# A change to a kernel

A Trainium2 kernel in Tile. Each change is traced through the code before it is run; then its result is given, and at the end why.

## The inputs

From the reference program:

~~~python
D_MODEL = 2048
BATCH = 1
SEQ = 256
DEPTH = 1
GRID_W = 64
N_MEM = 256
HEAD_DIM = 128
NA_HEADS = 8
NA_WIN_ROWS = 8
NA_WIN_COLS = 16
SG_GROUPS = 4
SG_CHUNK = 128
MEM_HEADS = 4
D_NA = NA_HEADS * HEAD_DIM
D_SG = SG_GROUPS * HEAD_DIM
D_MEM = MEM_HEADS * HEAD_DIM
D_MIX = D_NA + D_SG + D_MEM
D_IN = 3 * D_NA + 2 * D_SG + D_MEM
D_FF = 5632
EPS = 1e-6
NEG_INF = -1e30
kernel_name = "hybrid_natten_gmlp_memxattn_macaron"
_drawn_inputs = setup_inputs
def setup_inputs(seed: int = 0) -> dict:
    key = jax.random.key(seed)
    ks = jax.random.split(key, 32)
    L = DEPTH
    def nrm(k, shape, scale):
        return jax.random.normal(k, shape, jnp.float32) * scale
    def gain(k, shape):
        return 1.0 + 0.05 * jax.random.normal(k, shape, jnp.float32)
    return {
        "x": nrm(ks[0], (BATCH, SEQ, D_MODEL), 1.0),
        "mem": nrm(ks[1], (BATCH, N_MEM, D_MODEL), 1.0),
        "ffn1_norm_pre": gain(ks[2], (L, D_MODEL)),
        "ffn1_w_gate_up": nrm(ks[3], (L, D_MODEL, 2 * D_FF), D_MODEL ** -0.5),
        "ffn1_w_down": nrm(ks[4], (L, D_FF, D_MODEL), D_FF ** -0.5),
        "ffn1_norm_post": gain(ks[5], (L, D_MODEL)),
        "mix_norm_pre": gain(ks[6], (L, D_MODEL)),
        "mem_norm": gain(ks[7], (L, D_MODEL)),
        "w_in": nrm(ks[8], (L, D_MODEL, D_IN), D_MODEL ** -0.5),
        "w_mem_kv": nrm(ks[9], (L, D_MODEL, 2 * D_MEM), D_MODEL ** -0.5),
        "na_rpb": nrm(ks[10], (L, NA_HEADS, 2 * NA_WIN_ROWS - 1, 2 * NA_WIN_COLS - 1), 0.1),
        "sg_ln_gain": gain(ks[11], (L, SG_GROUPS, HEAD_DIM)),
        "sg_ln_bias": nrm(ks[12], (L, SG_GROUPS, HEAD_DIM), 0.02),
        "sg_w_spatial": nrm(ks[13], (L, SG_GROUPS, SG_CHUNK, SG_CHUNK), SG_CHUNK ** -0.5),
        "sg_b_spatial": nrm(ks[14], (L, SG_GROUPS, SG_CHUNK), 0.02),
        "out_norm_na": gain(ks[15], (L, D_NA)),
        "out_norm_sg": gain(ks[16], (L, D_SG)),
        "out_norm_mem": gain(ks[17], (L, D_MEM)),
        "w_out": nrm(ks[18], (L, D_MIX, D_MODEL), D_MIX ** -0.5),
        "mix_norm_post": gain(ks[19], (L, D_MODEL)),
        "ffn2_norm_pre": gain(ks[20], (L, D_MODEL)),
        "ffn2_w_gate_up": nrm(ks[21], (L, D_MODEL, 2 * D_FF), D_MODEL ** -0.5),
        "ffn2_w_down": nrm(ks[22], (L, D_FF, D_MODEL), D_FF ** -0.5),
        "ffn2_norm_post": gain(ks[23], (L, D_MODEL)),
        "final_norm": gain(ks[24], (L, D_MODEL)),
    }
def setup_inputs(seed=0):
    import zlib
    import numpy as np
    out = dict(_drawn_inputs(seed))
    spreads = {}
    factors = {'sg_ln_gain': 3.228,
     'sg_ln_bias': 8.0,
     'sg_b_spatial': 8.0,
     'out_norm_sg': 3.215,
     'out_norm_mem': 3.365,
     'ffn2_norm_post': 3.634}
    for name, (base, spread) in spreads.items():
        noise = np.random.default_rng([zlib.crc32(name.encode()), seed]).standard_normal(out[name].shape)
        drawn = base * np.exp(spread * noise) if base else spread * noise
        out[name] = __import__('jax').numpy.asarray(drawn.astype(out[name].dtype))
    for name, factor in factors.items():
        out[name] = (out[name] * factor).astype(out[name].dtype)
    return out
~~~

## The kernel

This version passes the check below.

~~~python
import bisect
from contextlib import ExitStack
import concourse.bass as bass
import concourse.tile as tile
from concourse import mybir
from concourse.masks import make_identity
from concourse._compat import with_exitstack
F32 = mybir.dt.float32
F32R = mybir.dt.float32r
AF = mybir.ActivationFunctionType
ALU = mybir.AluOpType
AX = mybir.AxisListType
ET = mybir.EngineType
P = 128
T = 256
NT = T // P
D = 2048
FF = 5632
CH = 512
KG = 4
EPS = 1e-6
WARM = 9
TURN = 16
NA_H = 8
SG_G = 4
MEM_H = 4
HD = 128
D_NA = NA_H * HD
D_SG = SG_G * HD
D_MEM = MEM_H * HD
SCALE = HD ** -0.5
GELU_A = 0.7978845608028654
GELU_B = GELU_A * 0.044715
C_F1, C_MIX, C_MEM, C_F2, C_OUT, C_BS, C_MH = 0, 16, 32, 48, 64, 80, 84
N_COLS = 88
@with_exitstack
def encoder_layer(ctx: ExitStack, tc: tile.TileContext, x, xt, mem, memt, f1_gu, f1_dn, f2_gu, f2_dn, w_in, w_kv, w_out,
                  cols, bias, ws_t, rows, out):
    nc = tc.nc
    PS = bass.MemoryType.PSUM
    const = ctx.enter_context(tc.tile_pool(name="const", bufs=1))
    res = ctx.enter_context(tc.tile_pool(name="res", bufs=1))
    actp = ctx.enter_context(tc.tile_pool(name="actp", bufs=8))
    wraw = ctx.enter_context(tc.tile_pool(name="wraw", bufs=3))
    wsp = ctx.enter_context(tc.tile_pool(name="wsp", bufs=4))
    tmp = ctx.enter_context(tc.tile_pool(name="tmp", bufs=7))
    rowp = ctx.enter_context(tc.tile_pool(name="rowp", bufs=1))
    small = ctx.enter_context(tc.tile_pool(name="small", bufs=4))
    scratch = ctx.enter_context(tc.tile_pool(name="scratch", bufs=2, space=bass.MemoryType.DRAM))
    psum = ctx.enter_context(tc.tile_pool(name="psum", bufs=8, space=PS))
    ctx.enter_context(tc.manual_schedule(engines={ET.PE, ET.SP}))
    ident = const.tile([P, P], F32, name="ident")
    make_identity(nc, ident)
    ones = const.tile([P, P], F32, name="ones")
    nc.gpsimd.memset(ones, 1.0)
    col = const.tile([P, N_COLS], F32, name="col")
    mhalf = col[:, C_MH:C_MH + 4]
    H = res.tile([P, NT, D], F32, name="H")
    nc.scalar.dma_start(out=col, in_=cols)
    warm = tmp.tile([P, CH], F32, name="warm", tag="junk", bufs=1)
    nc.scalar.activation(out=warm[:, 0:1], in_=ones[:, 0:1], func=AF.Tanh)
    warm_ps = psum.tile([P, CH], F32, name="warm_ps", tag="ps")
    for i in range(WARM):
        nc.tensor.matmul(warm_ps[:, 0:P], lhsT=ones, rhs=ones, start=True, stop=True)
    side = []
    step = [0]
    def later(delay, fn, makes=None, t=None):
        bisect.insort(side, (step[0] + delay, fn, makes, t), key=lambda e: e[0])
    def run_side(pair=None, t=None):
        n = sum(1 for e in side if e[0] <= step[0])
        if pair is not None:
            for i, e in enumerate(side):
                if e[2] is pair and (t is None or e[3] is None or e[3] == t):
                    n = max(n, i + 1)
        for _ in range(n):
            side.pop(0)[1]()
    def run_all():
        while side:
            side.pop(0)[1]()
    def rsqrt_mean(ss, n, k=1, mul=1.0):
        s = 1.0 / (mul * mul)
        v = small.tile([P, k], F32, name="rv", tag=f"rv{k}")
        nc.vector.tensor_scalar(out=v, in0=ss, scalar1=s / n, scalar2=s * EPS, op0=ALU.mult, op1=ALU.add)
        r = small.tile([P, k], F32, name="rr", tag=f"rsq{k}", bufs=8)
        nc.gpsimd.tensor_tensor(out=r, in0=v, in1=mhalf[:, 0:k], op=ALU.pow)
        return r
    def sum_cols(parts):
        s = small.tile([P, 1], F32, name="ssum")
        nc.vector.reduce_sum(out=s, in_=parts, axis=AX.X)
        return s
    def square_sums(srcs):
        parts = small.tile([P, len(srcs)], F32, name="ssp", tag=f"ssp{len(srcs)}")
        for i, s in enumerate(srcs):
            square(s, parts[:, i:i + 1])
        return parts
    def square(src, acc):
        junk = tmp.tile([P, CH], F32, name="junk", tag="junk", bufs=1)
        nc.scalar.activation(out=junk, in_=src, func=AF.Square, accum_out=acc)
    def act_pair(name):
        hi = actp.tile([P, KG, T], F32R, name=f"h_{name}", tag="ahi")
        lo = actp.tile([P, KG, T], F32R, name=f"l_{name}", tag="alo")
        return hi, lo
    def split_out(src, hi, lo, scale=None):
        if scale is None:
            nc.scalar.copy(out=hi, in_=src)
            nc.vector.tensor_tensor(out=lo, in0=src, in1=hi.bitcast(F32), op=ALU.subtract)
        else:
            nc.scalar.activation(out=hi, in_=src, func=AF.Copy, scale=scale)
            nc.vector.scalar_tensor_tensor(out=lo, in0=src, scalar=scale, in1=hi.bitcast(F32),
                                           op0=ALU.mult, op1=ALU.subtract)
    def transpose4(src, t, pair, gcol=None, eng=None):
        pt = psum.tile([P, KG, P], F32, name="pt", tag="ps")
        for j in range(KG):
            nc.tensor.transpose(out=pt[:, j, :], in_=src[:, j * P:(j + 1) * P], identity=ident)
        hi, lo = pair
        ts = slice(t * P, (t + 1) * P)
        if gcol is not None:
            v = tmp.tile([P, CH], F32, name="tg", tag="tmp").rearrange("p (j n) -> p j n", j=KG)
            if eng is nc.scalar:
                for j in range(KG):
                    nc.scalar.activation(out=v[:, j, :], in_=pt[:, j, :], func=AF.Copy,
                                         scale=col[:, gcol + j:gcol + j + 1])
            else:
                nc.vector.tensor_tensor(out=v, in0=pt, in1=col[:, gcol:gcol + KG].unsqueeze(2).to_broadcast([P, KG, P]),
                                        op=ALU.mult)
            pt = v
        split_out(pt, hi[:, :, ts], lo[:, :, ts])
    def turn(b, c, srcs, pair):
        B = P // KG
        for t in range(NT):
            nc.vector.transpose(out=b[:, t, :], in_=srcs[t])
        d = scratch.tile([P, NT, CH], F32, name="blkd", tag="blkd")
        nc.gpsimd.dma_start(out=d, in_=b)
        for q in range(KG):
            nc.gpsimd.dma_start(out=c[q * B:(q + 1) * B].rearrange("i t (a c) -> i t a c", a=KG),
                                in_=d[:, :, q * P:(q + 1) * P].rearrange("(a i) t c -> i t a c", a=KG))
        def split(t):
            v = c[:, t, :].rearrange("p (a k j) -> p k a j", a=KG, k=KG)
            hi, lo = [x[:, :, t * P:(t + 1) * P].rearrange("p k (a j) -> p k a j", a=KG) for x in pair]
            split_out(v, hi, lo)
        return split
    def load_T(src, q, pair, gcol, half, eng, r=None):
        hi, lo = pair
        raw = tmp.tile([P, CH], F32, name="rawT", tag="tmp").rearrange("p (j n) -> p j n", j=2)
        eng.dma_start(out=raw, in_=src[2 * q + half])
        for j in range(2):
            kt = 2 * half + j
            g = col[:, gcol + q * KG + kt:gcol + q * KG + kt + 1]
            if r is None:
                split_out(raw[:, j, :], hi[:, kt, :], lo[:, kt, :], g)
            else:
                nc.vector.scalar_tensor_tensor(out=raw[:, j, :], in0=raw[:, j, :], scalar=g, in1=r, op0=ALU.mult,
                                               op1=ALU.mult)
        if r is not None:
            split_out(raw, hi[:, 2 * half:2 * half + 2, :], lo[:, 2 * half:2 * half + 2, :])
    def load_unit(w, k0, nk, c0, fine=False):
        raw = wraw.tile([P, KG, CH], F32, name="raw", tag="raw")
        src = w[c0 // CH, k0 // KG][:, k0 % KG:k0 % KG + nk, :]
        for j in range(0, nk, 1 if fine else nk):
            e = j + 1 if fine else nk
            nc.sync.dma_start(out=raw[:, j:e, :], in_=src[:, j:e, :])
        got = []
        for j in range(0, nk, 2):
            hi = wsp.tile([P, 2, CH], F32R, name="whi", tag="whi")
            lo = wsp.tile([P, 2, CH], F32R, name="wlo", tag="wlo")
            for i in range(0, 2, 1 if fine else 2):
                a, b = slice(i, i + 1 if fine else 2), slice(j + i, j + i + 1 if fine else j + 2)
                nc.scalar.copy(out=hi[:, a, :], in_=raw[:, b, :])
                nc.vector.tensor_tensor(out=lo[:, a, :], in0=raw[:, b, :], in1=hi[:, a, :].bitcast(F32), op=ALU.subtract)
            got.append((hi, lo))
        return got
    def mm_unit(ps, t, pair, half, w, first, last):
        hi, lo = pair
        whi, wlo = w
        ts = slice(t * P, (t + 1) * P)
        for j in range(2):
            kt = 2 * half + j
            f, l = first and j == 0, last and j == 1
            nc.tensor.matmul(ps, lhsT=hi[:, kt, ts], rhs=whi[:, j, :], start=f, stop=False)
            nc.tensor.matmul(ps, lhsT=hi[:, kt, ts], rhs=wlo[:, j, :], start=False, stop=False)
            nc.tensor.matmul(ps, lhsT=lo[:, kt, ts], rhs=whi[:, j, :], start=False, stop=l)
    def gemm(pairs, w, k0, c0, skew_in=False, skew_out=False, feed=None, nk=KG, done=None):
        ps = [psum.tile([P, CH], F32, name=f"pg{t}", tag="ps") for t in range(NT)]
        n = 2 * len(pairs)
        units = []
        order = [(u, t) for u in range(n) for t in range(NT)]
        S = min(4, n)
        if skew_in:
            order = [(u, t) for t in range(NT) for u in range(S)] + [(u, t) for u, t in order if u >= S]
        if skew_out:
            order = [(u, t) for u, t in order if u < n - S] + [(u, t) for t in range(NT) for u in range(n - S, n)]
        for u, t in order:
            while len(units) <= u:
                if feed:
                    feed(len(units))
                units += load_unit(w, k0 + 2 * len(units), nk, c0, nk < KG and len(units) < 2)
            run_side(pairs[u // 2], t)
            mm_unit(ps[t], t, pairs[u // 2], u % 2, units[u], u == 0, u == n - 1)
            if done and u == n - 1:
                done(t, ps[t])
            step[0] += 1
            run_side()
        return ps
    def gemm_pair(pairs, w, k0, cols, done):
        ps = [[psum.tile([P, CH], F32, name=f"pg{t}", tag="ps") for t in range(NT)] for _ in cols]
        n = 2 * len(pairs)
        for us in (range(0, n - 2, 2), range(n - 2, n, 2)):
            for g, c0 in enumerate(cols):
                for u0 in us:
                    for u, unit in enumerate(load_unit(w, k0 + 2 * u0, KG, c0), u0):
                        for t in range(NT):
                            run_side(pairs[u // 2], t)
                            mm_unit(ps[g][t], t, pairs[u // 2], u % 2, unit, u == 0, u == n - 1)
                            if u == n - 1:
                                done(g, t, ps[g][t])
                            step[0] += 1
                            run_side()
    def gemm_T(pairs, w, c0, done):
        ps = [psum.tile([P, CH], F32, name=f"pT{h}", tag="ps")[:, 0:T] for h in range(4)]
        n = 2 * len(pairs)
        units = []
        order = [(u, h) for u in range(n - 2) for h in range(4)] + [(u, h) for h in range(4) for u in (n - 2, n - 1)]
        for i, (u, h) in enumerate(order):
            while len(units) <= u:
                units += load_unit(w, 2 * len(units), KG, c0)
            pair = pairs[u // 2]
            run_side(pair)
            hi, lo = pair
            whi, wlo = units[u]
            hs = slice(h * P, (h + 1) * P)
            for j in range(2):
                kt = 2 * (u % 2) + j
                f, l = u == 0 and j == 0, u == n - 1 and j == 1
                nc.tensor.matmul(ps[h], lhsT=whi[:, j, hs], rhs=hi[:, kt, :], start=f, stop=False)
                nc.tensor.matmul(ps[h], lhsT=whi[:, j, hs], rhs=lo[:, kt, :], start=False, stop=False)
                nc.tensor.matmul(ps[h], lhsT=wlo[:, j, hs], rhs=hi[:, kt, :], start=False, stop=l)
            if u == n - 1:
                done(h, ps[h])
            if i % 2:
                step[0] += 1
                run_side()
    def token_rows(name):
        return [res.tile([P, D], F32, name=f"{name}{t}", tag=f"F{t}") for t in range(NT)]
    def row_bcast(i, n=D, off=0, pool=None, tag="row", eng=None):
        g = (pool or rowp).tile([P, n], F32, name="grow", tag=tag)
        (eng or nc.scalar).dma_start(out=g, in_=rows[i:i + 1, off:off + n].to_broadcast([P, n]))
        return g
    def row_scale(src):
        return [rsqrt_mean(sum_cols(square_sums([src[:, t, q * CH:(q + 1) * CH] for q in range(4)])), D)
                for t in range(NT)]
    def ffn(trn, xT, w_gu, w_dn, F, on_last, feeds=None, beside_down=None):
        half_r, rr = [], []
        n_ch = FF // CH
        parts = [range(0, 4), range(4, 8), range(8, 11)]
        for ip, part in enumerate(parts):
            aT = []
            for c in part:
                feed_g, feed_u = feeds if c == 0 and feeds else (None, None)
                g = gemm(xT, w_gu, 0, c * CH, skew_in=(c == 0 and not feeds), feed=feed_g, nk=2 if feed_g else KG)
                u = None
                if feed_u:
                    u = gemm(xT, w_gu, 0, FF + c * CH, feed=feed_u)
                if c == 0:
                    for r in row_scale(H):
                        a = small.tile([P, 1], F32, name="half_r", bufs=4)
                        b = small.tile([P, 1], F32, name="rr2", bufs=4)
                        nc.vector.tensor_scalar_mul(a, r, 0.5)
                        nc.vector.tensor_tensor(out=b, in0=a, in1=r, op=ALU.mult)
                        half_r.append(a)
                        rr.append(b)
                s = []
                for t in range(NT):
                    th = tmp.tile([P, CH], F32, name="th", tag="tmp")
                    nc.scalar.activation(out=th, in_=g[t], func=AF.Tanh, scale=half_r[t])
                    nc.vector.scalar_tensor_tensor(out=th, in0=th, scalar=1.0, in1=g[t], op0=ALU.add, op1=ALU.mult)
                    s.append(th)
                u = u or gemm(xT, w_gu, 0, FF + c * CH)
                pair = act_pair("aT")
                for t in range(NT):
                    nc.vector.scalar_tensor_tensor(out=s[t], in0=s[t], scalar=rr[t], in1=u[t], op0=ALU.mult,
                                                   op1=ALU.mult)
                split = turn(*[trn.tile([P, NT, CH], F32, name=n, tag=n) for n in ("blk", "trn")], s, pair)
                for t in range(NT):
                    later(8 + t, lambda split=split, t=t: split(t), pair, t)
                aT.append(pair)
            last = ip == len(parts) - 1
            def done(oc, t, d):
                f = F[t][:, oc * CH:(oc + 1) * CH]
                def add():
                    nc.vector.tensor_tensor(out=f, in0=f, in1=d, op=ALU.add)
                if ip == 0:
                    nc.scalar.copy(out=f, in_=d)
                elif not last:
                    add()
                else:
                    on_last(oc, t, f, add)
            gemm_pair(aT, w_dn, part[0] * KG, (0, CH), done)
            if beside_down:
                beside_down(ip, 0)
                beside_down(ip, 1)
            for oc in (2, 3):
                gemm(aT, w_dn, part[0] * KG, oc * CH, skew_out=last and oc == 3,
                     done=lambda t, d, oc=oc: done(oc, t, d))
                if beside_down:
                    beside_down(ip, oc)
    class PostNorm:
        def __init__(self, row, mul, eng=None):
            self.g = row_bcast(row, eng=eng)
            self.mul = mul
            self.r, self.f = {}, {}
            self.parts = [small.tile([P, 4], F32, name="pp", tag="pp") for _ in range(NT)]
        def piece(self, oc, t, f, dst=None):
            square(f, self.parts[t][:, oc:oc + 1])
            self.f[t, oc] = f if dst is None else dst
            nc.vector.tensor_tensor(out=self.f[t, oc], in0=f, in1=self.g[:, oc * CH:(oc + 1) * CH], op=ALU.mult)
        def finish(self, t):
            self.factor(t)
            for q in range(4):
                self.update(t, q)
        def factor(self, t):
            self.r[t] = rsqrt_mean(sum_cols(self.parts[t]), D, mul=self.mul)
        def update(self, t, q):
            c = slice(q * CH, (q + 1) * CH)
            nc.vector.scalar_tensor_tensor(out=H[:, t, c], in0=self.f[t, q], scalar=self.r[t], in1=H[:, t, c],
                                           op0=ALU.mult, op1=ALU.add)
    F = token_rows("F")
    xT = [act_pair("xT") for _ in range(4)]
    def first_xT(u):
        load_T(xt, u // 2, xT[u // 2], C_F1, u % 2, nc.sync)
    def first_rows(u):
        if u in (2, 4):
            t = u // 2 - 1
            for q in range(4):
                c = slice(q * CH, (q + 1) * CH)
                nc.sync.dma_start(out=H[:, t, c], in_=x[t * P:(t + 1) * P, c])
        elif u == 6:
            post.append(PostNorm(0, 0.5, nc.sync))
    post = []
    memT = []
    r_mem = res.tile([P, T], F32, name="r_mem")
    def mem_rows():
        for t in range(NT):
            m = []
            for c in range(4):
                m.append(tmp.tile([P, CH], F32, name="memrow", tag="tmp"))
                nc.scalar.dma_start(out=m[c], in_=mem[t * P:(t + 1) * P, c * CH:(c + 1) * CH])
            r = rsqrt_mean(sum_cols(square_sums(m)), D)
            dg = tmp.tile([P, CH], F32, name="dg", tag="tmp")[:, 0:P]
            nc.vector.tensor_scalar_mul(dg, ident, r)
            def spread(dg=dg, t=t):
                ps = psum.tile([P, CH], F32, name="ps_d", tag="ps")[:, 0:P]
                nc.tensor.matmul(ps, lhsT=ones, rhs=dg, start=True, stop=True)
                nc.scalar.copy(out=r_mem[:, t * P:(t + 1) * P], in_=ps)
            later(8, spread)
    def memory_T(ip, oc):
        if (ip, oc) == (1, 0):
            mem_rows()
        if ip == 2:
            memT.append(act_pair("mT"))
            for half in range(2):
                load_T(memt, oc, memT[oc], C_MEM, half, nc.scalar, r_mem)
    with tc.tile_pool(name="trn1", bufs=1) as trn:
        ffn(trn, xT, f1_gu, f1_dn, F, lambda oc, t, f, add: (add(), post[0].piece(oc, t, f)), feeds=(first_xT, first_rows),
            beside_down=memory_T)
    for t in range(NT):
        post[0].finish(t)
    with ExitStack() as mctx:
        mx = mctx.enter_context(tc.tile_pool(name="mx", bufs=1))
        Z = res.tile([P, D], F32, name="Z", tag="F0").rearrange("p (i t n) -> p i t n", i=2, t=NT)
        zu, zv = Z[:, 0], Z[:, 1]
        tb = res.tile([P, D], F32, name="tb", tag="F1").rearrange("p (i t n) -> p i t n", i=2, t=NT)
        wsT = mx.tile([P, SG_G, P], F32, name="wsT")
        nc.scalar.dma_start(out=wsT, in_=ws_t)
        ln = row_bcast(4)
        ln_g, ln_b = ln[:, 0:CH], ln[:, CH:2 * CH]
        hT = [act_pair("hT") for _ in range(4)]
        for t in range(NT):
            r = rsqrt_mean(sum_cols(square_sums([H[:, t, q * CH:(q + 1) * CH] for q in range(4)])), D)
            for q in range(4):
                def norm(t=t, q=q, r=r):
                    hn = tmp.tile([P, CH], F32, name="hn", tag="tmp")
                    nc.vector.tensor_scalar_mul(hn, H[:, t, q * CH:(q + 1) * CH], r)
                    later(2, lambda: transpose4(hn, t, hT[q], C_MIX + q * KG), hT[q], t)
                later(8 + 5 * t + q, norm)
        def head_pair(name):
            return [mx.tile([P, 4, T], F32R, name=f"{name}{i}", tag=f"{name}{i}") for i in range(2)]
        def heads(pairs, w, c0, name):
            hi, lo = head_pair(name)
            ps = gemm(pairs, w, 0, c0)
            split = turn(tb[:, 0], tb[:, 1], ps, (hi, lo))
            for t in range(NT):
                later(TURN - 2 + t, lambda t=t: split(t))
            return hi, lo
        def heads_T(pairs, w, c0, name):
            if name == "q":
                q1 = res.tile([P, 2, 4, T], F32R, name="q1", tag="F1")
                hi, lo = q1[:, 0], q1[:, 1]
            else:
                hi, lo = head_pair(name)
            gemm_T(pairs, w, c0, lambda h, ps: split_out(ps, hi[:, h, :], lo[:, h, :]))
            return hi, lo
        def values(pairs, w, c0, name):
            hi, lo = [mx.tile([P, NT, CH], F32R, name=f"{name}{i}", tag=f"{name}{i}") for i in range(2)]
            gemm(pairs, w, 0, c0, done=lambda t, ps: split_out(ps, hi[:, t, :], lo[:, t, :]))
            return hi, lo
        def mm3(ps, a, b, first=True, last=True):
            nc.tensor.matmul(ps, lhsT=a[0], rhs=b[0], start=first, stop=False)
            nc.tensor.matmul(ps, lhsT=a[0], rhs=b[1], start=False, stop=False)
            nc.tensor.matmul(ps, lhsT=a[1], rhs=b[0], start=False, stop=last)
        yT = [act_pair("yT") for _ in range(4)]
        def attend(q, k, v, h, b, acc, first, done=None):
            hh = h % 4
            state = {}
            def load_bias():
                if b is not None:
                    state["b"] = tmp.tile([P, CH], F32, name="bt", tag="tmp").rearrange("p (t k) -> p t k", t=NT)
                    nc.scalar.dma_start(out=state["b"], in_=b)
            def scores():
                ps = psum.tile([P, CH], F32, name="ps_s", tag="ps").rearrange("p (t k) -> p t k", t=NT)
                for t in range(NT):
                    mm3(ps[:, t, :], [a[:, hh, t * P:(t + 1) * P] for a in q], [a[:, hh, :] for a in k])
                s = tmp.tile([P, CH], F32, name="s", tag="tmp").rearrange("p (t k) -> p t k", t=NT)
                nm = small.tile([P, NT], F32, name="nm")
                if b is not None:
                    nc.vector.scalar_tensor_tensor(out=s, in0=ps, scalar=SCALE, in1=state["b"], op0=ALU.mult, op1=ALU.add)
                    src, scale = s, 1.0
                else:
                    src, scale = ps, SCALE
                nc.vector.tensor_reduce(out=nm, in_=src, axis=AX.X, op=ALU.max, negate=True)
                if b is None:
                    nc.vector.tensor_scalar_mul(nm, nm, SCALE)
                l = small.tile([P, NT], F32, name="l")
                for t in range(NT):
                    nc.scalar.activation(out=s[:, t, :], in_=src[:, t, :], func=AF.Exp, bias=nm[:, t:t + 1],
                                         scale=scale, accum_out=l[:, t:t + 1])
                rl = small.tile([P, NT], F32, name="rl")
                nc.vector.reciprocal(out=rl, in_=l)
                for t in range(NT):
                    nc.vector.tensor_scalar_mul(s[:, t, :], s[:, t, :], rl[:, t:t + 1])
                state["s"] = s
            def flip():
                s = state["s"]
                pp = psum.tile([P, CH], F32, name="ps_p", tag="ps").rearrange("p (t k) -> p t k", t=NT)
                for t in range(NT):
                    for kt in range(NT):
                        nc.tensor.transpose(out=pp[:, kt, t * P:(t + 1) * P], in_=s[:, t, kt * P:(kt + 1) * P],
                                            identity=ident)
                p = [tmp.tile([P, NT, T], F32R, name=f"p{i}", tag="tmp") for i in range(2)]
                split_out(pp, *p)
                state["p"] = p
            def mix():
                p = state["p"]
                po = psum.tile([P, CH], F32, name="ps_o", tag="ps")[:, 0:T]
                for kt in range(NT):
                    mm3(po, [a[:, kt, hh * P:(hh + 1) * P] for a in v], [a[:, kt, :] for a in p], kt == 0, kt == NT - 1)
                hi, lo = yT[h // 4]
                split_out(po, hi[:, hh, :], lo[:, hh, :], col[:, C_OUT + h:C_OUT + h + 1])
                if first:
                    nc.scalar.square(out=acc, in_=po)
                else:
                    sq = tmp.tile([P, CH], F32, name="sq", tag="tmp")[:, 0:T]
                    nc.scalar.square(out=sq, in_=po)
                    nc.vector.tensor_tensor(out=acc, in0=acc, in1=sq, op=ALU.add)
                if done:
                    done()
            return load_bias, scores, flip, mix
        def attend_all(heads, y, gap, h0, wait=0):
            for i, hd in enumerate(heads):
                for at, fn in zip((0, 3, 10, 14 - (h0 > 3)), hd):
                    later(wait + at + gap * i, fn, y)
        def token_sums(acc, n, r):
            ps = psum.tile([P, CH], F32, name="ps_r", tag="ps")[:, 0:NT]
            for t in range(NT):
                nc.tensor.matmul(ps[:, t:t + 1], lhsT=acc[:, t * P:(t + 1) * P], rhs=ones[:, 0:1], start=True, stop=True)
            r.append(rsqrt_mean(ps, n, NT))
        km = heads(memT, w_kv, 0, "k")
        vm = values(memT, w_kv, CH, "v")
        qm = heads(hT, w_in, 3 * D_NA + 2 * D_SG, "q")
        acc_m = mx.tile([P, T], F32, name="acc_m", tag="acc")
        r_m, r_n = [], []
        attend_all([attend(qm, km, vm, 12 + h, None, acc_m, h == 0) for h in range(MEM_H)], yT[3], 7, 0, TURN - 2)
        later(TURN + 38, lambda: token_sums(acc_m, D_MEM, r_m), yT[3])
        def gelu(ps, dst):
            z = tmp.tile([P, CH], F32, name="z", tag="tmp")
            w = tmp.tile([P, CH], F32, name="zw", tag="tmp")
            nc.scalar.activation(out=w, in_=ps, func=AF.Square)
            nc.vector.tensor_scalar(out=w, in0=w, scalar1=2 * GELU_B, scalar2=2 * GELU_A, op0=ALU.mult, op1=ALU.add)
            nc.scalar.activation(out=z, in_=ps, func=AF.Copy, scale=0.5)
            nc.vector.tensor_tensor(out=w, in0=w, in1=z, op=ALU.mult)
            nc.scalar.activation(out=w, in_=w, func=AF.Tanh)
            nc.vector.scalar_tensor_tensor(out=dst, in0=w, scalar=1.0, in1=z, op0=ALU.add, op1=ALU.mult)
        def gate(t):
            st = small.tile([P, SG_G, nc.vector.BN_STATS_DIM], F32, name="st")
            mv = small.tile([P, SG_G, nc.vector.BN_AGGR_DIM], F32, name="mv")
            for g in range(SG_G):
                nc.vector.bn_stats(out=st[:, g, :], in_=zv[:, t, g * P:(g + 1) * P])
                nc.vector.bn_aggr(out=mv[:, g, :], in_=st[:, g, :])
            rs = small.tile([P, SG_G], F32, name="rs")
            nc.vector.tensor_scalar_add(rs, mv[:, :, 1], EPS)
            nc.gpsimd.tensor_tensor(out=rs, in0=rs, in1=mhalf[:, 0:SG_G], op=ALU.pow)
            vn = tmp.tile([P, CH], F32, name="vn", tag="tmp")
            for g in range(SG_G):
                c = slice(g * P, (g + 1) * P)
                nc.vector.tensor_scalar(out=vn[:, c], in0=zv[:, t, c], scalar1=mv[:, g, 0:1], scalar2=rs[:, g:g + 1],
                                        op0=ALU.subtract, op1=ALU.mult)
            nc.vector.tensor_tensor(out=vn, in0=vn, in1=ln_g, op=ALU.mult)
            nc.vector.tensor_tensor(out=vn, in0=vn, in1=ln_b, op=ALU.add)
            def mix():
                pm = psum.tile([P, CH], F32, name="ps_m", tag="ps")
                for g in range(SG_G):
                    c = slice(g * P, (g + 1) * P)
                    nc.tensor.matmul(pm[:, c], lhsT=wsT[:, g, :], rhs=vn[:, c], start=True, stop=True)
                y = tmp.tile([P, CH], F32, name="ysg", tag="tmp")
                for g in range(SG_G):
                    c = slice(g * P, (g + 1) * P)
                    nc.vector.scalar_tensor_tensor(out=y[:, c], in0=pm[:, c], scalar=col[:, C_BS + g:C_BS + g + 1],
                                                   in1=zu[:, t, c], op0=ALU.add, op1=ALU.mult)
                r = rsqrt_mean(square_sums([y]), D_SG)
                nc.vector.tensor_scalar_mul(y, y, r)
                later(8, lambda: transpose4(y, t, yT[2], C_OUT + 8), yT[2])
            later(6 + 2 * t, mix, yT[2])
        def gate_value(t, ps):
            gelu(ps, zv[:, t, :])
        def gate_input(t, ps):
            gelu(ps, zu[:, t, :])
            gate(t)
        gemm(hT, w_in, 0, 3 * D_NA + D_SG, done=gate_value)
        acc_n = mx.tile([P, T], F32, name="acc_n", tag="acc")
        q = heads(hT, w_in, 0, "q")
        gemm(hT, w_in, 0, 3 * D_NA, done=gate_input)
        k = heads(hT, w_in, D_NA, "k")
        v = values(hT, w_in, 2 * D_NA, "v")
        for hf in range(2):
            if hf:
                q = heads_T(hT, w_in, CH, "q")
                v = values(hT, w_in, 2 * D_NA + CH, "v")
                k = heads_T(hT, w_in, D_NA + CH, "k")
            attend_all([attend(q, k, v, hf * 4 + hh, bias[hf * 4 + hh].rearrange("(t p) k -> p t k", p=P), acc_n,
                               hf + hh == 0) for hh in range(4)], yT[hf], 6 - hf, 4 * hf)
        M = token_rows("M")
        post2 = PostNorm(1, 1.0)
        for oc in range(4):
            c = slice(oc * CH, (oc + 1) * CH)
            def from_mem(t, ps):
                nc.scalar.activation(out=M[t][:, c], in_=ps, func=AF.Copy, scale=r_m[0][:, t:t + 1])
            def from_gate(t, ps):
                nc.vector.tensor_tensor(out=M[t][:, c], in0=M[t][:, c], in1=ps, op=ALU.add)
            gemm(yT[3:4], w_out, 12, oc * CH, done=from_mem)
            gemm(yT[2:3], w_out, 8, oc * CH, done=from_gate)
        run_all()
        token_sums(acc_n, D_NA, r_n)
        xT = [act_pair("xT") for _ in range(4)]
        for oc in range(4):
            c = slice(oc * CH, (oc + 1) * CH)
            def done(t, pn):
                nc.vector.scalar_tensor_tensor(out=M[t][:, c], in0=pn, scalar=r_n[0][:, t:t + 1], in1=M[t][:, c],
                                               op0=ALU.mult, op1=ALU.add)
                post2.piece(oc, t, M[t][:, c])
                if oc == 3:
                    post2.finish(t)
                    for q in range(4):
                        later(4 + q, lambda t=t, q=q: transpose4(H[:, t, q * CH:(q + 1) * CH], t, xT[q], C_F2 + q * KG,
                                                                    nc.scalar if t == 0 or q % 2 else None),
                              xT[q], t)
            gemm(yT[0:2], w_out, 0, oc * CH, skew_out=oc == 3, done=done)
    F2 = token_rows("F2")
    with tc.tile_pool(name="fin", bufs=1) as fin, tc.tile_pool(name="trn2", bufs=1) as trn:
        post3 = PostNorm(2, 0.5)
        g_fin = row_bcast(3, D, 0, fin, "gfin")
        o = [[F2[t][:, q * CH:(q + 1) * CH] for q in range(3)] + [fin.tile([P, CH], F32, name="o", tag=f"o{t}")]
             for t in range(NT)]
        def gain(t, q):
            c = slice(q * CH, (q + 1) * CH)
            nc.vector.tensor_tensor(out=o[t][q], in0=H[:, t, c], in1=g_fin[:, c], op=ALU.mult)
        def update(t):
            sums[t] = small.tile([P, 4], F32, name="fs", tag="ssp4")
            for q in range(4):
                post3.update(t, q)
                square(H[:, t, q * CH:(q + 1) * CH], sums[t][:, q:q + 1])
        def factor(t):
            rf[t] = rsqrt_mean(sum_cols(sums[t]), D)
        def store(t, q, eng):
            if eng is nc.vector:
                nc.vector.tensor_scalar_mul(o[t][q], o[t][q], rf[t])
            else:
                nc.scalar.activation(out=o[t][q], in_=o[t][q], func=AF.Copy, scale=rf[t])
            nc.sync.dma_start(out=out[t * P:(t + 1) * P, q * CH:(q + 1) * CH], in_=o[t][q])
        def final(oc, t, f, add):
            if oc < 3:
                add()
                post3.piece(oc, t, f)
            elif t == 0:
                ends.enter_context(tc.manual_schedule(engines={ET.DVE, ET.Activation, ET.Pool}))
                add()
                post3.piece(oc, t, f, o[t][3])
                post3.factor(0)
                update(0)
            else:
                add()
                post3.piece(oc, t, f, o[t][3])
                post3.factor(1)
                factor(0)
                gain(0, 0)
                gain(0, 1)
                store(0, 0, nc.scalar)
                store(0, 1, nc.scalar)
                update(1)
                gain(0, 2)
                store(0, 2, nc.scalar)
                gain(0, 3)
                gain(1, 0)
                store(0, 3, nc.scalar)
                factor(1)
                gain(1, 1)
                gain(1, 2)
                store(1, 0, nc.vector)
                store(1, 1, nc.scalar)
                gain(1, 3)
                store(1, 3, nc.vector)
                store(1, 2, nc.scalar)
        sums, rf = {}, {}
        with ExitStack() as ends:
            ffn(trn, xT, f2_gu, f2_dn, F2, final)
def _layout(inp):
    import numpy as np
    a = {k: np.asarray(v) for k, v in inp.items()}
    def colsof(v):
        return np.ascontiguousarray(v.reshape(-1, P).T)
    cols = np.concatenate([colsof(a["ffn1_norm_pre"][0]), colsof(a["mix_norm_pre"][0]), colsof(a["mem_norm"][0]),
                           colsof(a["ffn2_norm_pre"][0]), colsof(a["out_norm_na"][0]), colsof(a["out_norm_sg"][0]),
                           colsof(a["out_norm_mem"][0]), a["sg_b_spatial"][0].T,
                           np.full((P, 4), -0.5, np.float32)], axis=1)
    rows = np.zeros((5, D), np.float32)
    rows[0], rows[1], rows[2] = a["ffn1_norm_post"][0], a["mix_norm_post"][0], a["ffn2_norm_post"][0]
    rows[3] = a["final_norm"][0]
    rows[4, 0:CH] = a["sg_ln_gain"][0].reshape(-1)
    rows[4, CH:2 * CH] = a["sg_ln_bias"][0].reshape(-1)
    R, W, WR, WC = 4, 64, 8, 16
    r, c = np.divmod(np.arange(T), W)
    start = np.clip(c - WC // 2, 0, W - WC)
    inside = (c[None, :] >= start[:, None]) & (c[None, :] < start[:, None] + WC)
    dr = r[None, :] - r[:, None] + WR - 1
    dc = np.clip(c[None, :] - c[:, None], -(WC - 1), WC - 1) + WC - 1
    bias = np.where(inside[None], a["na_rpb"][0][:, dr, dc], np.float32(-1e30))
    ws_t = np.ascontiguousarray(a["sg_w_spatial"][0].transpose(2, 0, 1))
    def blocks(w):
        k, n = w.shape
        return w.reshape(k // (KG * P), KG, P, n // CH, CH).transpose(3, 0, 2, 1, 4)
    def down(w):
        k, n = w.shape
        b = P // KG
        return w.reshape(k // CH, KG, KG, b, n // CH, CH).transpose(4, 0, 1, 3, 2, 5).reshape(n // CH, k // CH, P, KG, CH)
    def by_head(w, *at):
        w = w.copy()
        b = P // KG
        for c in at:
            w[:, c:c + CH] = w[:, c:c + CH].reshape(-1, KG, KG, b).transpose(0, 2, 1, 3).reshape(-1, CH)
        return w
    def turned(v):
        return v.T.reshape(D // (2 * P), 2, P, T).transpose(0, 2, 1, 3)
    return {
        "x": a["x"][0], "xt": turned(a["x"][0]), "mem": a["mem"][0], "memt": turned(a["mem"][0]),
        "f1_gu": blocks(a["ffn1_w_gate_up"][0]), "f1_dn": down(a["ffn1_w_down"][0]),
        "f2_gu": blocks(a["ffn2_w_gate_up"][0]), "f2_dn": down(a["ffn2_w_down"][0]),
        "w_in": blocks(by_head(a["w_in"][0], 0, D_NA, 3 * D_NA + 2 * D_SG)),
        "w_kv": blocks(by_head(a["w_mem_kv"][0], 0)), "w_out": blocks(a["w_out"][0]),
        "cols": cols, "bias": bias, "ws_t": ws_t, "rows": rows,
    }
def kernel(**inputs):
    import numpy as np
    import concourse.bacc as bacc
    from concourse.bass_utils import run_bass_kernel_spmd as run
    nc = bacc.Bacc("TRN2", target_bir_lowering=False, num_devices=1)
    arrays, args = {}, []
    for name, a in _layout(inputs).items():
        a = np.ascontiguousarray(a)
        arrays[f"in_{name}"] = a
        args.append(nc.dram_tensor(f"in_{name}", a.shape, mybir.dt.from_np(a.dtype), kind="ExternalInput").ap())
    args.append(nc.dram_tensor("out", (T, D), F32, kind="ExternalOutput").ap())
    with tile.TileContext(nc) as tc:
        encoder_layer(tc, *args)
    r = run(nc, [arrays], core_ids=[0])
    return r.results[0]["out"].reshape(1, T, D)
~~~

## The check

Each version is built for the chip and then run in the instruction-level simulator with its race detector on. The run must end, and the outputs must be finite and agree with the reference within bounds. A version can fail by a data race, a semaphore race, a deadlock, NaN or inf, wrong values, a read of memory that it has not written, or a refusal by the build. The simulator fills memory that was never written with NaN and refuses most reads of bytes that still belong to an earlier tile. Tile gives a tile its slot at its first write; tiles of one tag take their slots in the order in which the code first writes them, while other ready work may be reordered; a deadlock over slots is found when the kernel is built.

## Change 1, to the kernel above

~~~diff
--- before.py
+++ after.py
@@ -19,7 +19,7 @@
 CH = 512
 KG = 4
 EPS = 1e-6
-WARM = 9
+WARM = 10
 TURN = 16
 NA_H = 8
 SG_G = 4
@@ -153,22 +153,18 @@
                                                op1=ALU.mult)
         if r is not None:
             split_out(raw, hi[:, 2 * half:2 * half + 2, :], lo[:, 2 * half:2 * half + 2, :])
-    def load_unit(w, k0, nk, c0, fine=False):
+    def split_unit(raw, n=2):
+        hi = wsp.tile([P, 2, CH], F32R, name="whi", tag="whi")
+        lo = wsp.tile([P, 2, CH], F32R, name="wlo", tag="wlo")
+        for i in range(0, 2, n):
+            a = slice(i, i + n)
+            nc.scalar.copy(out=hi[:, a, :], in_=raw[:, a, :])
+            nc.vector.tensor_tensor(out=lo[:, a, :], in0=raw[:, a, :], in1=hi[:, a, :].bitcast(F32), op=ALU.subtract)
+        return hi, lo
+    def load_units(w, k0, c0):
         raw = wraw.tile([P, KG, CH], F32, name="raw", tag="raw")
-        src = w[c0 // CH, k0 // KG][:, k0 % KG:k0 % KG + nk, :]
-        for j in range(0, nk, 1 if fine else nk):
-            e = j + 1 if fine else nk
-            nc.sync.dma_start(out=raw[:, j:e, :], in_=src[:, j:e, :])
-        got = []
-        for j in range(0, nk, 2):
-            hi = wsp.tile([P, 2, CH], F32R, name="whi", tag="whi")
-            lo = wsp.tile([P, 2, CH], F32R, name="wlo", tag="wlo")
-            for i in range(0, 2, 1 if fine else 2):
-                a, b = slice(i, i + 1 if fine else 2), slice(j + i, j + i + 1 if fine else j + 2)
-                nc.scalar.copy(out=hi[:, a, :], in_=raw[:, b, :])
-                nc.vector.tensor_tensor(out=lo[:, a, :], in0=raw[:, b, :], in1=hi[:, a, :].bitcast(F32), op=ALU.subtract)
-            got.append((hi, lo))
-        return got
+        nc.sync.dma_start(out=raw, in_=w[c0 // CH, k0 // KG])
+        return [split_unit(raw[:, j:j + 2, :]) for j in (0, 2)]
     def mm_unit(ps, t, pair, half, w, first, last):
         hi, lo = pair
         whi, wlo = w
@@ -179,7 +175,33 @@
             nc.tensor.matmul(ps, lhsT=hi[:, kt, ts], rhs=whi[:, j, :], start=f, stop=False)
             nc.tensor.matmul(ps, lhsT=hi[:, kt, ts], rhs=wlo[:, j, :], start=False, stop=False)
             nc.tensor.matmul(ps, lhsT=lo[:, kt, ts], rhs=whi[:, j, :], start=False, stop=l)
-    def gemm(pairs, w, k0, c0, skew_in=False, skew_out=False, feed=None, nk=KG, done=None):
+    def first_gemm(pairs, w, c0, feed):
+        ps = [psum.tile([P, CH], F32, name=f"pg{t}", tag="ps") for t in range(NT)]
+        n = 2 * len(pairs)
+        for u in range(n):
+            feed(u)
+            if u % 2 == 0:
+                raw = wraw.tile([P, KG, CH], F32, name="raw", tag="raw")
+            k = 1 if u < 2 else 2
+            for j in range(2 * (u % 2), 2 * (u % 2) + 2, k):
+                nc.sync.dma_start(out=raw[:, j:j + k, :], in_=w[c0 // CH, u // 2][:, j:j + k, :])
+            unit = split_unit(raw[:, 2 * (u % 2):2 * (u % 2) + 2, :], k)
+            if u < 2:
+                whi, wlo = unit
+                for j in range(2):
+                    hi, lo = [x[:, 2 * u + j, :] for x in pairs[0]]
+                    for t in range(NT):
+                        ts = slice(t * P, (t + 1) * P)
+                        nc.tensor.matmul(ps[t], lhsT=hi[:, ts], rhs=whi[:, j, :], start=u + j == 0, stop=False)
+                        nc.tensor.matmul(ps[t], lhsT=lo[:, ts], rhs=whi[:, j, :], start=False, stop=False)
+                    for t in range(NT):
+                        nc.tensor.matmul(ps[t], lhsT=hi[:, t * P:(t + 1) * P], rhs=wlo[:, j, :], start=False, stop=False)
+            else:
+                for t in range(NT):
+                    mm_unit(ps[t], t, pairs[u // 2], u % 2, unit, False, u == n - 1)
+                    step[0] += 1
+        return ps
+    def gemm(pairs, w, k0, c0, skew_in=False, skew_out=False, feed=None, done=None):
         ps = [psum.tile([P, CH], F32, name=f"pg{t}", tag="ps") for t in range(NT)]
         n = 2 * len(pairs)
         units = []
@@ -193,7 +215,7 @@
             while len(units) <= u:
                 if feed:
                     feed(len(units))
-                units += load_unit(w, k0 + 2 * len(units), nk, c0, nk < KG and len(units) < 2)
+                units += load_units(w, k0 + 2 * len(units), c0)
             run_side(pairs[u // 2], t)
             mm_unit(ps[t], t, pairs[u // 2], u % 2, units[u], u == 0, u == n - 1)
             if done and u == n - 1:
@@ -207,7 +229,7 @@
         for us in (range(0, n - 2, 2), range(n - 2, n, 2)):
             for g, c0 in enumerate(cols):
                 for u0 in us:
-                    for u, unit in enumerate(load_unit(w, k0 + 2 * u0, KG, c0), u0):
+                    for u, unit in enumerate(load_units(w, k0 + 2 * u0, c0), u0):
                         for t in range(NT):
                             run_side(pairs[u // 2], t)
                             mm_unit(ps[g][t], t, pairs[u // 2], u % 2, unit, u == 0, u == n - 1)
@@ -222,7 +244,7 @@
         order = [(u, h) for u in range(n - 2) for h in range(4)] + [(u, h) for h in range(4) for u in (n - 2, n - 1)]
         for i, (u, h) in enumerate(order):
             while len(units) <= u:
-                units += load_unit(w, 2 * len(units), KG, c0)
+                units += load_units(w, 2 * len(units), c0)
             pair = pairs[u // 2]
             run_side(pair)
             hi, lo = pair
@@ -255,11 +277,12 @@
         for ip, part in enumerate(parts):
             aT = []
             for c in part:
-                feed_g, feed_u = feeds if c == 0 and feeds else (None, None)
-                g = gemm(xT, w_gu, 0, c * CH, skew_in=(c == 0 and not feeds), feed=feed_g, nk=2 if feed_g else KG)
                 u = None
-                if feed_u:
-                    u = gemm(xT, w_gu, 0, FF + c * CH, feed=feed_u)
+                if feeds and c == 0:
+                    g = first_gemm(xT, w_gu, 0, feeds[0])
+                    u = gemm(xT, w_gu, 0, FF, feed=feeds[1])
+                else:
+                    g = gemm(xT, w_gu, 0, c * CH, skew_in=c == 0, feed=feeds[c + 1] if feeds and c + 1 < len(feeds) else None)
                 if c == 0:
                     for r in row_scale(H):
                         a = small.tile([P, 1], F32, name="half_r", bufs=4)
@@ -327,13 +350,18 @@
     xT = [act_pair("xT") for _ in range(4)]
     def first_xT(u):
         load_T(xt, u // 2, xT[u // 2], C_F1, u % 2, nc.sync)
+    def rows_of_x(*qs):
+        for i in qs:
+            t, q = divmod(i, 4)
+            c = slice(q * CH, (q + 1) * CH)
+            nc.sync.dma_start(out=H[:, t, c], in_=x[t * P:(t + 1) * P, c])
     def first_rows(u):
-        if u in (2, 4):
-            t = u // 2 - 1
-            for q in range(4):
-                c = slice(q * CH, (q + 1) * CH)
-                nc.sync.dma_start(out=H[:, t, c], in_=x[t * P:(t + 1) * P, c])
-        elif u == 6:
+        rows_of_x(*{4: (0, 1, 2), 6: (3, 4, 5)}.get(u, ()))
+    def next_rows(u):
+        if u == 0:
+            rows_of_x(6, 7)
+    def gain_row(u):
+        if u == 4:
             post.append(PostNorm(0, 0.5, nc.sync))
     post = []
     memT = []
@@ -360,7 +388,7 @@
             for half in range(2):
                 load_T(memt, oc, memT[oc], C_MEM, half, nc.scalar, r_mem)
     with tc.tile_pool(name="trn1", bufs=1) as trn:
-        ffn(trn, xT, f1_gu, f1_dn, F, lambda oc, t, f, add: (add(), post[0].piece(oc, t, f)), feeds=(first_xT, first_rows),
+        ffn(trn, xT, f1_gu, f1_dn, F, lambda oc, t, f, add: (add(), post[0].piece(oc, t, f)), feeds=(first_xT, first_rows, next_rows, gain_row),
             beside_down=memory_T)
     for t in range(NT):
         post[0].finish(t)
@@ -370,7 +398,7 @@
         zu, zv = Z[:, 0], Z[:, 1]
         tb = res.tile([P, D], F32, name="tb", tag="F1").rearrange("p (i t n) -> p i t n", i=2, t=NT)
         wsT = mx.tile([P, SG_G, P], F32, name="wsT")
-        nc.scalar.dma_start(out=wsT, in_=ws_t)
+        nc.sync.dma_start(out=wsT, in_=ws_t)
         ln = row_bcast(4)
         ln_g, ln_b = ln[:, 0:CH], ln[:, CH:2 * CH]
         hT = [act_pair("hT") for _ in range(4)]
~~~

### Trace

1. The diff, in order.
 - `WARM` goes from 9 to 10: one more warm-up matmul into `warm_ps`.
 - `load_unit` is replaced by `split_unit` and `load_units`: tags `raw`, `whi`, `wlo`.
 - New `first_gemm`: two PSUM banks `pg0`, `pg1`, the same tags, its own matmul order for u < 2.
 - `gemm` loses `nk`; `gemm_pair` and `gemm_T` call `load_units`.
 - `ffn` picks `first_gemm` for c = 0 with feeds, and otherwise passes `feeds[c + 1]` to the gate gemm.
 - The loads of `H` are spread by `rows_of_x`, `first_rows`, `next_rows`; `PostNorm(0, ...)` moves to `gain_row`.
 - The feeds tuple grows to four entries.
 - The `wsT` load moves from the scalar queue to the sync queue.

2. `WARM`: trip 9 writes `warm_ps[:, 0:P]` with `start=True, stop=True`, as trips 0 to 8 do. Operands are `ones`, written by the memset. Nothing reads the result, so an extra overwrite on the same engine alters no value.

3. `split_unit` and `load_units`. With n = 2, `range(0, 2, 2)` gives one pass over `slice(0, 2)`. `load_units` slices `raw[:, 0:2, :]` and `raw[:, 2:4, :]`, so each half is [P, 2, 512], matching `hi`. The old source was `[:, k0 % KG : k0 % KG + nk, :]`; every caller now advances in twos of units, so k0 = part*4 + 0, 4, 8, all multiples of 4, and `w[c0 // CH, k0 // KG]` is the full block. `w_out` calls use k0 = 12, 8, 0, also multiples of 4. Bytes and order of the weights are the same.

4. `first_gemm`, u = 0: does every operand have a writer? `feed(0)` calls `first_xT(0)`, so `load_T` writes kt 0 and 1 of `xT[0]`. `raw` is allocated, k = 1, and two DMAs write `raw[:, 0:1]` and `raw[:, 1:2]`. `split_unit(..., 1)` makes two one-row passes. `lhsT` is `x[:, 0, :]`, then `x[:, 1, :]`, both written.
 u = 1: `feed(1)` writes kt 2 and 3; DMAs write rows 2 and 3 of the same `raw`; matmuls use `2 * u + j` = 2, 3.
 u = 2: a new `raw`, rows 0:2 in one DMA, and `mm_unit` with pair 1, half 0.
 u = 7: pair 3, half 1, `raw[:, 2:4]`. The indices agree.

5. Accumulation flags in `first_gemm`. For `pg0` and `pg1` the first matmul has `start` true only at u + j == 0, on hi×whi. Each t has its own bank, so one start does not clear the other's bits. At (0, 0) the order is ps[0] start, ps[0] lo, ps[1] start, ps[1] lo, then both wlo products. Later `mm_unit` has `first` False, and `l` is true at u = 7, j = 1. Three products per kt, eight units of two: 16 kt, or K = 2048. The sums are complete.

6. Slots in `first_gemm`. `raw` has 3 buffers and units take 4 tiles in turn; `whi`/`wlo` have 4 and 8 are taken. Each `split_unit` is followed by its matmuls before the next unit is written, so a release needs only earlier PE work. `side` is empty here, so omitting `run_side` drops no work; `step` ends at 12 and shifts no relative delays. No cycle shows.

7. `feeds` in `ffn`. For ip = 0, c takes 0, 1, 2, 3. c = 0: `first_gemm` with `feeds[0]`, then the up gemm with `feeds[1]` = `first_rows`. c = 1: the gate gemm gets `feeds[2]` = `next_rows`. c = 2: `feeds[3]` = `gain_row`. c = 3: 4 < 4 is false, so None. In a gemm of n = 8, `feed(len(units))` is called with 0, 2, 4, 6.

8. `gain_row` fires at u = 4 of c = 2. `post[0]` is first used in the last part, ip = 2, so the append comes earlier. The second ffn has no feeds and computes its gate with `skew_in` at c = 0. These close.

9. Who writes `H`, and when? `first_rows` at u = 4 issues pieces 0, 1, 2, which are H[:, 0, 0:1536]. At u = 6 it issues 3, 4, 5: `divmod(3, 4)` = (0, 3), then (1, 0) and (1, 1). So after the up gemm of c = 0, H[:, 0, :] and H[:, 1, 0:1024] have writers. Pieces 6 and 7, H[:, 1, 1024:2048], come only from `next_rows(0)`, in the gate gemm of c = 1.

10. Is there a read of those columns before that? Immediately after the up gemm, still in the c = 0 trip, stands `if c == 0: for r in row_scale(H):`. `row_scale` evaluates `square_sums([src[:, t, q * CH:(q + 1) * CH] for q in range(4)])` for t = 0 and 1. For t = 1, q = 2 and 3 the Square activations read H[:, 1, 1024:1536] and H[:, 1, 1536:2048]. In the old code `first_rows` at u = 2 and u = 4 loaded all eight pieces before this point.

11. Could scheduling put the DMA first? Dependencies are taken in traced order. The Square is traced before the DMA that writes its bytes, so the relation is a write after a read, and the DMA waits for the Square. The read therefore precedes the write on every schedule. `H` has its own name in a `bufs=1` pool and nothing else writes it before; only the rows' DMAs do. Those bytes hold the simulator's NaN fill, and `accum_out` would carry it into `half_r[1]` and `rr[1]`, hence into tanh and the whole second token tile.

12. `wsT` on the sync queue: the DMA is traced before `gate`'s mix, which reads it, and Tile places the wait. The queue is in order, and the load has no dependency on later sync work. Nothing is found there.

13. Weighing. The products, flags, indices and slots of `first_gemm` hold. The one fault is the read in `row_scale(H)` of H[:, 1, 1024:2048], whose writers are traced one trip later. It is certain on every schedule and met early, at the first ffn's c = 0. The forecast is a read of never-written memory; if the simulator lets that read through, NaN follows directly from it.

Verdict before the run: it reads memory that it has not written, or goes out of bounds (chance of passing: 3 in 100).

### Result

The version read memory that it had not written, or went out of bounds.

~~~text
RuntimeError: Attempt to read data for sbuf tensor H_94 (id: 9) accessed memory that's uninitialized
~~~

## Trying a fix

Steps 9 to 11 already found it: the message's `H_94 (id: 9)` is the SBUF tile `H`, whose columns `H[:, 1, 1024:2048]` are read by `row_scale(H)` before `rows_of_x(6, 7)` is traced. Pieces 6 and 7 must be issued by the end of `first_rows`.

~~~diff
--- before.py
+++ after.py
@@ -357,8 +357,5 @@
             nc.sync.dma_start(out=H[:, t, c], in_=x[t * P:(t + 1) * P, c])
     def first_rows(u):
-        rows_of_x(*{4: (0, 1, 2), 6: (3, 4, 5)}.get(u, ()))
-    def next_rows(u):
-        if u == 0:
-            rows_of_x(6, 7)
+        rows_of_x(*{2: (0, 1), 4: (2, 3, 4), 6: (5, 6, 7)}.get(u, ()))
     def gain_row(u):
         if u == 4:
@@ -389,5 +386,5 @@
                 load_T(memt, oc, memT[oc], C_MEM, half, nc.scalar, r_mem)
     with tc.tile_pool(name="trn1", bufs=1) as trn:
-        ffn(trn, xT, f1_gu, f1_dn, F, lambda oc, t, f, add: (add(), post[0].piece(oc, t, f)), feeds=(first_xT, first_rows, next_rows, gain_row),
+        ffn(trn, xT, f1_gu, f1_dn, F, lambda oc, t, f, add: (add(), post[0].piece(oc, t, f)), feeds=(first_xT, first_rows, None, gain_row),
             beside_down=memory_T)
     for t in range(NT):
~~~

Feeds at u = 2, 4 and 6 now issue 2 + 3 + 3 = 8 pieces, each once, in the up gemm traced before `row_scale(H)`. The `None` keeps `gain_row` at c = 2, and `gemm` skips a feed of `None`. No tile or slot is added. What remains is a second fault hidden by the early stop, perhaps in the order of `first_gemm` or in the moved `wsT` load; neither shows one in the code. Chance of passing: 93 in 100.

The patched version passed the check.

The run confirms that the patched version passes the check; it was not run on a chip. The patch cures the fault and gives up `next_rows`, the later load of pieces 6 and 7. The change of pieces at u = 2 and u = 4 was not tested apart. One phrase is too strong: "must be issued by the end of `first_rows`". Any place traced before `row_scale(H)` would supply the writer.

## Why change 1 failed

The check states the rule: bytes are written before they are read. Tile takes dependencies in traced order, so a load traced after a read waits for that read instead of feeding it. Before the change, `first_rows` issued four pieces at u = 2 and four at u = 4, all inside the up gemm traced ahead of the sums. By the code, a chip would be harmed too: the sum of squares for the second tile would take whatever bytes lay there.

The trace in hindsight. Step 10 decided it, with step 9's piece count, and step 11's ordering argument holds: scheduling cannot rescue the read.

Step 3 is false in its list "k0 = part*4 + 0, 4, 8": the bases in the down projection are `part[0] * KG` = 0, 16, 32, and the two four-pair parts also add 12. All remain multiples of 4, so its conclusion stands.

Step 6 is false where it says that a release needs only earlier PE work. No matmul reads a `raw` tile: the copies on the scalar engine and the subtractions on the vector engine release it, and those subtractions also read `whi`. All of that work is traced before the next unit, so its finding of no cycle stands.

Step 11's spread of NaN into `half_r[1]` and `rr[1]` was not seen in a run; the simulator stopped at the read. The patched version keeps `first_gemm`, `split_unit`, `load_units` and `wsT` on the sync queue, and its pass bears out the conclusions of steps 3 to 6 and 12 in the simulator. The trace named no second fault, and none showed.

To carry over. When loads of a resident tile are spread over later loop trips through callbacks, list which pieces each callback writes and in which trip. Compare that with the first statement that reads each piece, since Tile orders a load traced after the read behind it.
